# A change to a kernel

A Trainium2 kernel in raw Bass. Each change is traced through the code before it is run; then its result is given, and at the end why.

## The inputs

From the reference program:

~~~python
D_MODEL = 1024
BATCH = 1
SEQ = 256
DEPTH = 1
DEC_BATCH = 8
DEC_SEQ = 8
PAST_LEN = 2048
PAGE_SIZE = 128
W_LRU = D_MODEL
N_LRU_BLOCKS = 8
LRU_BLOCK = W_LRU // N_LRU_BLOCKS
CONV_WIDTH = 4
LRU_C = 8.0
RWKV_HEAD = 64
N_RWKV_HEADS = D_MODEL // RWKV_HEAD
W_RWKV = N_RWKV_HEADS * RWKV_HEAD
LORA_W = 64
LORA_A = 64
LORA_G = 160
RWKV_COLS = 3 * W_RWKV + LORA_W + LORA_A + LORA_G
GN_EPS = 64e-5
IN_COLS = 2 * W_LRU + RWKV_COLS + 2 * D_MODEL
N_GROUPS = 4
EXPERTS_PER_GROUP = 8
N_EXPERTS = N_GROUPS * EXPERTS_PER_GROUP
D_EXPERT = 256
TOP_K_INNER = 2
NORM_EPS = 1e-6
kernel_name = 'hawk_rwkv7_hier_moe_step'
~~~

The reference program's inputs, by name, type and shape:

~~~text
x_prompt: float32 [1, 256, 1024]
x_sample: float32 [8, 8, 1024]
state_conv: float32 [1, 8, 3, 1024]
state_lru: float32 [1, 8, 1024]
state_shift: float32 [1, 8, 3360]
state_wkv: float32 [1, 8, 16, 64, 64]
norm1: float32 [1, 1024]
w_in: float32 [1, 1024, 7456]
conv_w: float32 [1, 4, 1024]
conv_b: float32 [1, 1024]
lru_wx: float32 [1, 8, 128, 128]
lru_bx: float32 [1, 1024]
lru_wa: float32 [1, 8, 128, 128]
lru_ba: float32 [1, 1024]
lru_a_param: float32 [1, 1024]
rwkv_mu: float32 [1, 3360]
rwkv_w0: float32 [1, 1024]
rwkv_w2: float32 [1, 64, 1024]
rwkv_a0: float32 [1, 1024]
rwkv_a2: float32 [1, 64, 1024]
rwkv_g2: float32 [1, 160, 1024]
rwkv_k_k: float32 [1, 1024]
rwkv_k_a: float32 [1, 1024]
rwkv_r_k: float32 [1, 16, 64]
rwkv_ln_w: float32 [1, 1024]
rwkv_ln_b: float32 [1, 1024]
w_out: float32 [1, 1024, 1024]
norm2: float32 [1, 1024]
router_group: float32 [1, 1024, 4]
router_group_b: float32 [1, 4]
router_expert: float32 [1, 1024, 32]
router_expert_b: float32 [1, 32]
exp_gate: float32 [1, 32, 1024, 256]
exp_up: float32 [1, 32, 1024, 256]
exp_down: float32 [1, 32, 256, 1024]
final_norm: float32 [1024]
~~~

## The kernel

This version passes the check below. Parts that the changes do not touch are left out, as marked.

~~~python
from contextlib import ExitStack
import concourse.bass as bass
from concourse import mybir
F32 = mybir.dt.float32
I32 = mybir.dt.int32
U32 = mybir.dt.uint32
ALU = mybir.AluOpType
ACT = mybir.ActivationFunctionType
AX = mybir.AxisListType
P = 128
D = 1024
KC = D // P
NPROMPT = 256
NB, TB = 8, 8
NSAMPLE = NB * TB
N = NPROMPT + NSAMPLE
TILES = [(0, 128), (128, 128), (256, 64)]
HEAD = 64
PAIRS = 8
CH = 32
NCH = NPROMPT // CH
RWKV = 3 * D + 64 + 64 + 160
NMU = 27
# ... lines 24 to 26 left out
NG, NE_G, NE, DE = 4, 8, 32, 256
CAP = 64
NOV = (2 * N) // (CAP + 1)
ROWS = (NE + NOV) * CAP
COL = {"lx": 0, "ly": D, "r": 2 * D, "k": 3 * D, "v": 4 * D, "gl": 2 * D + RWKV, "gr": 3 * D + RWKV}
NEXT = ("zw", "r", "za", "k", "v", "ss", "lx")
TURN = [("ly", "a"), ("bon", "a"), ("zw", "a"), ("za", "a"), ("r", "a"), ("k", "a"), ("gx", "a"), ("v", "a"),
        ("ga", "a"), ("ss", "d"), ("gl", "a"), ("g", "d"), ("gr", "a"), ("mean", "d"), ("lx", "a"), ("var", "a")]
# ... lines 35 to 37 left out
        self.order, self.before = order, [x[1] for x in before]
# ... lines 39 to 45 left out
AHEAD = Products([(n, dict(TURN)[n]) for n in ("r", "zw", "za", "k", "v", "ss", "lx")], [])
FULL = Products(TURN, AHEAD.order)
LAST = Products([x for x in TURN if x[0] not in NEXT], AHEAD.order)
VEC = {"conv_w": 0, "conv_b": 32, "lru_bx": 40, "lru_ba": 48, "a_param": 56, "w0": 64, "a0": 72,
# ... lines 50 to 61 stand in the diff
    r = np.arange(P)[:, None]
    q = np.arange(P)[None, :]
    def put(name, a):
        c[:a.shape[0], CONST[name][0]:CONST[name][0] + a.shape[1]] = a
    put("ident", (r == q) * 1.0)
    put("blk", (r // HEAD == q // HEAD) * 1.0)
    put("blkmean", (r // HEAD == q // HEAD) / HEAD)
    same = r // CH == q // CH
    strict, incl = same & (r < q), same & (r <= q)
    put("maskp", np.concatenate([strict, incl, strict, incl], 1) * 1.0)
    r6, q6 = r[:64], q[:, :64]
    same6 = r6 // TB == q6 // TB
    put("masks", np.concatenate([same6 & (r6 < q6), same6 & (r6 <= q6)] * 2, 1) * 1.0)
    lev = []
    for k in range(5):
        m = 1 << k
        lev.append((r // (2 * m) == q // (2 * m)) & (r // m % 2 == 0) & (q // m % 2 == 1))
    put("lev", np.concatenate(lev, 1) * 1.0)
# ... lines 80 to 90 left out
    put("j9", np.tile(np.arange(NOV), (P, 1)))
    put("misc", np.tile([[-0.5 * E_M05, GN_EPS, EPS, 1.0]], (P, 1)))
    ids = (np.arange(P)[:, None] + P * np.arange(3)[None]).astype(np.float32)
    return c, ids
class Chain:
    def __init__(self, eng, sem, i=0, per=0, before=0):
        self.eng, self.sem, self.base, self.n = eng, sem, (i * per + before if per else 0), 0
    def go(self, ins):
        ins.then_inc(self.sem, 1)
        self.n += 1
    def wait(self):
        self.eng.wait_ge(self.sem, self.base + self.n)
    def step(self, ins):
        self.go(ins)
        self.wait()
# ... lines 106 to 108 left out
def hawk_rwkv7_moe(nc, a, o):
    ctx = ExitStack()
    with ctx:
# ... lines 112 to 114 left out
        def S(name):
            if name not in sems:
                sems[name] = ctx.enter_context(nc.semaphore("s_" + name))
            return sems[name]
        bank = [ctx.enter_context(nc.psum_tensor(f"bank{j}", [P, 512], F32)) for j in range(8)]
        consts = sb("consts_sb", [P, NCONST])
        def C(name):
            return consts[:, CONST[name][0]:CONST[name][1]]
        ident, blk = C("ident"), C("blk")
        lev = C("lev").rearrange("p (k t) -> p k t", k=5)
        misc = C("misc")
        vrows = sb("vrows", [P, P])
        murows = sb("murows", [NMU, P])
        vT = sb("vT", [P, P])
        muT = sb("muT", [P, NMU])
        half = sb("half", [P, 32])
        ls4 = sb("ls4", [P, 8])
        lst = sb("lst", [P, 3, 8])
        cvT = sb("cvT", [P, KC, 32])
        shT = sb("shT", [P, NMU, NB])
# ... lines 135 to 138 left out
        xt = scratch2[:, :].rearrange("p (t d) -> p t d", t=3)
        scratch = sb("scratch", [P, 4096])
        xn = scratch[:, 0:3 * D].rearrange("p (t d) -> p t d", t=3)
        strows = scratch[0:32, 3 * D:4 * D]
        scratch3 = sb("scratch3", [P, 4096])
        shrows, rowP = scratch3[0:NB, 0:RWKV], scratch3[0:9, 0:NMU * P]
        xnT = sb("xnT", [P, KC, N])
        merged = sb("merged", [P, KC, N])
        wall = sb("wall", [P, len(COL) * KC * P])
        wbuf = {n: wall[:, j * KC * P:(j + 1) * KC * P].rearrange("p (k c) -> p k c", k=KC) for j, n in enumerate(COL)}
# ... lines 149 to 160 left out
        pad3 = sb("pad3", [P, 355])
# ... lines 162 to 186 left out
        Sst = part(NCH + 1, P)
# ... lines 188 to 199 left out
        mflat = merged[:].rearrange("p k n -> p (k n)")
# ... lines 201 to 215 left out
        rw = sb("rw", [P, KC, NG + NE])
        rb = sb("rb", [NG + NE, 1])
        lgT = sb("lgT", [NG + NE, N])
        lg = sb("lg", [P, 3, NG + NE])
        r1 = sb("r1", [P, 3, 24])
        dg, cg, ohg = sb("dg", [P, 3, NG]), sb("cg", [P, 3, NG]), sb("ohg", [P, 3, NG])
        le, leg, cand = sb("le", [P, 3, NE_G, NG]), sb("leg", [P, 3, NE_G]), sb("cand", [P, 3, NE_G])
        oh = [sb("oh1", [P, 3, NE_G]), sb("oh2", [P, 3, NE_G])]
        OH = [sb("OH1", [P, 3, NG, NE_G]), sb("OH2", [P, 3, NG, NE_G])]
        Mk, slot = sb("Mk", [P, 3, NE]), sb("slot", [P, 3, NE])
        cnt, xe, incl, exb = (sb(n, [P, NE]) for n in ("cnt", "xe", "incl", "exb"))
        le9 = ams[0:1].rearrange("p a b -> p (a b)")[:, 0:NOV * NE].rearrange("p (j e) -> p j e", j=NOV)
# ... lines 228 to 230 left out
        ids = sb("ids_sb", [P, 3])
        zu = sb("zu", [P, 32])
        tabr = ams[0:NE + NOV].rearrange("p a b -> p (a b)")[:, 448:448 + CAP]
        idx = sb("idx", [CAP, NE + NOV], U32)
        idxo = sb("idxo", [CAP, 1], U32)
# ... lines 236 to 242 stand in the diff
        def tpbank(L, name):
            return bank[L.bank(name)][:, 0:N]
        def tp_ready(eng, L, i, name):
            eng.wait_ge(S("tp"), L.made(i, name))
# ... lines 247 to 249 left out
        def seq(ap, at, pad, a0, a1):
            return ap[:, at:at + NB * (pad + TB)].rearrange("p (b t) -> p b t", b=NB)[:, :, a0:a1]
        def s88(ap):
            return ap.rearrange("p (b t) -> p b t", b=NB)
# ... lines 254 to 293 stand in the diff
            def next_loads(i, p):
                if i is not None:
                    free(i, "lx")
                for n in ("r", "k", "v", "lx"):
                    src = w_in[:, :, bass.ds(p * P + COL[n], P)]
                    if i is None and n == "lx":
                        sp.wait_ge(S("pre_mm"), 3)
                    sp.dma_start(wbuf[n][:], src).then_inc(S("w_" + n), 16)
                for dst, src in small:
                    sp.dma_start(dst, src[:, bass.ds(p * P, P)]).then_inc(S("w2a2_in"), 16)
            def free(i, n):
                if isinstance(i, int) and i == 0:
                    sp.wait_ge(S("tp"), AHEAD.made(0, n))
                else:
                    sp.wait_ge(S("tp"), FULL.made(i + -1, n))
            def own_loads(i, first):
                for n in ["ly", "gl", "gr"]:
                    src = w_in[:, :, bass.ds(i * P + COL[n], P)]
                    if not first:
                        sp.wait_ge(S("tp"), FULL.made(i + -1, n))
                    sp.dma_start(wbuf[n][:], src).then_inc(S("w_" + n), 16)
                    if n == "ly":
# ... lines 316 to 320 left out
                for j, name in enumerate(("lru_wx", "lru_wa")):
                    src = a[name][0].rearrange("n d e -> d n e")[:, bass.ds(i, 1), :].rearrange("d n e -> d (n e)")
                    sp.dma_start(wxa[:, j, :], src).then_inc(S("wxa_in"), 16)
                for dst, src in lora:
                    src = src[:, bass.ds(i * P, P)]
# ... lines 326 to 331 stand in the diff
                next_loads(i, i + 1)
            own_loads(PAIRS - 1, False)
            for j, n in enumerate(COL):
                sp.wait_ge(S("tp"), FULL.made(PAIRS - 2, n) if n in NEXT else LAST.made(PAIRS - 1, n))
                sp.dma_start(wo[j], a["w_out"][0, j * P:j * P + P, :]).then_inc(S("w_" + n), 16)
            sp.wait_ge(S("merged"), PAIRS)
            sp.wait_ge(S("sout"), PAIRS)
            sp.dma_start(wo[7], a["w_out"][0, 7 * P:8 * P, :]).then_inc(S("wo_in"), 16)
            sp.dma_start(x1[:, 0:2, :], a["x_prompt"][0].rearrange("(t p) d -> p t d", p=P)).then_inc(S("x1_in"), 16)
            sp.dma_start(x1[0:64, 2, :], a["x_sample"].rearrange("b t d -> (b t) d")).then_inc(S("x1_in"), 16)
            sp.dma_start(norm2b, a["norm2"].broadcast_to([P, D])).then_inc(S("x1_in"), 16)
            def gu_src(name, e):
                return a[name][0].rearrange("e (p k) f -> p e (k f)", k=KC)[:, bass.ds(e, 1), :].rearrange("p e x -> p (e x)")
            def dn_src(e):
                return a["exp_down"][0].rearrange("e (j p) d -> p e j d", p=P)[:, bass.ds(e, 1)].rearrange("p e j d -> p (e j) d")
            def weights(j, e, sem, before=None):
                if before is not None:
                    sp.wait_ge(S("gu"), before)
                for g, name in enumerate(("exp_gate", "exp_up")):
# ... lines 351 to 371 left out
            sp.dma_start(fnb, a["final_norm"].rearrange("(a d) -> a d", a=1).broadcast_to([P, D])).then_inc(S("fn_in"), 16)
# ... lines 373 to 379 left out
        def _(pool):
            def pair(i, first):
# ... lines 382 to 402 left out
                for t in range(2):
                    nc.gpsimd.tensor_tensor(bex[:, t], tm[:, t, 1, None, :].broadcast_to([P, 4, P]),
                                            C("cm")[:, :, None].broadcast_to([P, 4, P]), ALU.mult).then_inc(S("bex"), 1)
# ... lines 406 to 409 left out
                for c in range(2):
                    pool.wait_ge(S("gtm"), i * 2 + (c + 1))
                    nc.gpsimd.tensor_tensor(gt[:, 4 * c:4 * c + 4], gt[:, 4 * c:4 * c + 4],
                                            ident[:, None, :].broadcast_to([P, 4, P]), ALU.add).then_inc(S("gt"), 1)
# ... lines 414 to 417 left out
            pool.wait_ge(S("z_tab"), 32)
            pool.wait_ge(S("rt_in"), 16 * 5)
            for t, (_, n) in enumerate(TILES):
                for q in range(2):
                    pool.indirect_dma_start(tab, bass.IndirectOffsetOnAxis(ap=slotu[0:n, q, t:t + 1], axis=0),
                                            ids[0:n, t:t + 1], None).then_inc(S("tab"), 16)
            pool.wait_ge(S("tab"), 96)
            pool.dma_start(tabr, tab.rearrange("(e s) o -> e (s o)", s=CAP)).then_inc(S("tabr"), 16)
# ... lines 426 to 438 left out
            def carry(cell):
                nc.gpsimd.tensor_tensor(ovf[0:1, cell:cell + 1], misc[0:1, 0:1], misc[0:1, 0:1], ALU.add).then_inc(S("o_idx"), 1)
            n_ov = pool.value_load(ovi[0:1, NOV:NOV + 1], min_val=0, max_val=NOV)
            with pool.If(n_ov > 0):
                with pool.Fori(0, NOV) as j:
# ... lines 444 to 449 left out
                pool.wait_ge(S("y_out0"), 16 * NE + 32 * NOV)
            pool.wait_ge(S("fin0"), 1)
            for t, (_, n) in enumerate(TILES):
                for q in range(2):
                    pool.indirect_dma_start(ya[q][0:n, t, :], None, ybuf,
                                            bass.IndirectOffsetOnAxis(ap=slotu[0:n, q, t:t + 1], axis=0))\
                        .then_inc(S(f"ya{t}"), 16)
# ... lines 457 to 472 stand in the diff
                pe.wait_ge(S("xn"), t + 1)
                if j >= 2:
                    pe.wait_ge(S("xnT"), j - 1)
                for c in range(4):
                    d = (4 * (j % 2) + c) * P
# ... lines 478 to 488 stand in the diff
                    L, i = (AHEAD, 0) if isinstance(i, int) and i == 0 else (FULL, i + -1)
                    j += len(L.names)
                if j >= 0:
                    e, n = L.taken(i, j)
# ... lines 493 to 499 stand in the diff
            def single(L, i, name, lhsT, rhs):
                room(L, i, name)
                mm(tpbank(L, name), lhsT, rhs, start=True, stop=True).then_inc(S("tp"), 1)
# ... lines 503 to 508 left out
            def ss(L, i, p):
                pe.wait_ge(S("kk2"), p + 1)
                single(L, i, "ss", blk, kk2[:])
            def turn(i, first, last):
                L = LAST if last else FULL
                proj(L, i, "ly", i)
# ... lines 515 to 532 left out
                for t in (0, 2, 1):
                    t0, n = TILES[t]
# ... lines 535 to 647 left out
                for c in range(1, NCH):
# ... lines 649 to 652 left out
                    mm(bank[7 if t == 0 else 3][:, 128 * (c % 4):128 * (c % 4) + 128], gt[:, c, :], Sst[:, c, :], start=False,
                       stop=True, skip_group_check=True).then_inc(S("st_ps"), 1)
                    q = mm(bank[4][:, CH * c:CH * c + CH], Sst[:, c, :], rs[:, 1, CH * c:CH * c + CH], start=False,
                           stop=True, skip_group_check=True)
                    for k in ((c - 1,) if c < NCH - 1 else (c - 1, c)):
                        gr = mm(tpbank(L, "gr"), wbuf["gr"][:, k, :], xnT[:, k, :], start=(k == 0), stop=(k == KC - 1))
# ... lines 659 to 661 left out
                sample(NB - 1, i).then_inc(S("sm_ps"), 1)
                def lx(k0, k1):
                    for k in range(k0, k1):
                        q = mm(tpbank(L, "lx"), wbuf["lx"][:, k, :], xnT[:, k, :], start=(k == 0), stop=(k == KC - 1))
# ... lines 666 to 672 stand in the diff
                single(L, i, "mean", C("blkmean"), yT[:])
                tr(bank[6][0:64, 128:256], ysm[:, 0].rearrange("p b t -> p (b t)"), ident).then_inc(S("u_ps"), 1)
                if not last:
                    lx(KC // 2, KC - 1)
                pe.wait_ge(S("uex"), i + 1)
                pe.wait_ge(S("vex"), i + 1)
                if not last:
                    lx(KC - 1, KC).then_inc(S("tp"), 1)
# ... lines 681 to 686 left out
                single(L, i, "var", C("blkmean"), yc2[:])
                pe.wait_ge(S("state"), i * NCH + NCH)
                pe.wait_ge(S("supd"), i + 1)
                tr(bank[5][:, 0:128], Sst[:, NCH, :], ident)
# ... lines 691 to 699 left out
            proj(AHEAD, 0, "r", 0)
            zw(AHEAD, 0, 0)
            za(AHEAD, 0)
            proj(AHEAD, 0, "k", 0)
            proj(AHEAD, 0, "v", 0)
            ss(AHEAD, 0, 0)
            proj(AHEAD, 0, "lx", 0)
            turn(0, True, False)
            with pe.Fori(1, PAIRS - 1) as i:
                turn(i, False, False)
            turn(PAIRS - 1, False, True)
            def out(t):
# ... lines 712 to 718 stand in the diff
                        b = ob[2 * t + h][0:n] if t < 2 else ob[4][64 * h:64 * h + 64]
                        q = mm(b, merged[:, k, t0:t0 + n], wo[k][:, 512 * h:512 * h + 512], start=(k == 0), stop=(k == KC - 1))
                q.then_inc(S("wo_ps"), 1)
            def x2(t):
                n = TILES[t][1]
                pe.wait_ge(S("xn2"), t + 1)
                for j in range(2):
                    if t:
                        pe.wait_ge(S("xn2T"), 2 * t + j - 1)
                    for c in range(4):
                        d = (4 * j + c) * P
                        q = tr(bank[0 if j else 7][:, c * P:c * P + n], xn2[0:n, t, d:d + P], ident[0:n, 0:n])
                    q.then_inc(S("x2T_ps"), 1)
            ob = [bank[j] for j in (0, 3, 4, 6, 2)]
            pe.wait_ge(S("sout"), PAIRS)
            out(0)
            for c in range(KC):
                q = tr(bank[1 if c < 4 else 5][0:36, 128 * (c % 4):128 * (c % 4) + 128], lastL[:, c, :], ident)
# ... lines 737 to 742 left out
            pe.wait_ge(S("rt_in"), 16 * 5)
# ... lines 744 to 769 left out
            tr(bank[1][0:CAP, 0:NE + NOV], tabr, ident[0:NE + NOV, 0:NE + NOV]).then_inc(S("idx_ps"), 1)
# ... lines 771 to 786 left out
            def experts(i, first, last):
                for j in range(4):
# ... lines 789 to 805 left out
                    tr(bank[4][:, 0:128], hh, ident).then_inc(S("hT_ps"), 1)
# ... lines 807 to 818 left out
            n_ov = pe.value_load(ovi[0:1, NOV:NOV + 1], min_val=0, max_val=NOV)
            with pe.If(n_ov > 0):
                with pe.Fori(0, NOV) as j:
                    pe.wait_ge(S("xg0"), j * 16 + 16 * (NE // 4 + 1))
                    pe.wait_ge(S("ye"), j + NE)
                    mm(bank[5][:, 0:128], ident, ident, start=True, stop=True)
# ... lines 825 to 827 left out
                    mm(bank[5][:, 0:128], ident, ident, start=True, stop=True)
                    GU(bank[2], xgT[:, 0], wgu[0]).then_inc(S("gu"), 1)
                    pe.wait_ge(S("h"), j + (NE + 1))
                    tr(bank[4][:, 0:128], hh, ident).then_inc(S("hT_ps"), 1)
                    pe.wait_ge(S("hT"), j + (NE + 1))
                    mm(bank[5][:, 0:128], ident, ident, start=True, stop=True)
                    DN(bank[6], wdn[0]).then_inc(S("dn"), 1)
# ... lines 835 to 844 stand in the diff
                A(rowst[0:n, 3 + t:4 + t], rowst[0:n, t:t + 1], ACT.Sqrt, bias=misc[0:n, 2:3], scale=1.0 / D).then_inc(S("rms"), 1)
            act.wait_ge(S("vecc"), 1)
            A(lst[:, 0, :], vT[:, VEC["a_param"]:VEC["a_param"] + 8], ACT.Abs).then_inc(S("lsa"), 1)
            act.wait_ge(S("lsa"), 1)
            A(lst[:, 1, :], lst[:, 0, :], ACT.Exp, scale=-1.0).then_inc(S("lsa"), 1)
            act.wait_ge(S("lsa"), 2)
# ... lines 851 to 857 stand in the diff
            A(lw[0:64, 0, :], lw[0:64, 0, :], ACT.Tanh)
            A(lw[:, 1, :], lw[:, 1, :], ACT.Tanh, scale=0.5)
            A(lw[0:32, 2, :], lw[0:32, 2, :], ACT.Tanh, scale=0.5).then_inc(S("lwt"), 1)
# ... lines 861 to 863 left out
                A(seq(buf, pad + 256, pad, pad, pad + TB), s88(tpbank(L, name)[:, 256:N]), ACT.Copy).then_inc(S("taken_a"), 1)
            def evac_mix(L, i, p, n):
                act.wait_ge(S("mixed"), p * 3 + (1 + "rkv".index(n)))
# ... lines 867 to 872 stand in the diff
                    act.wait_ge(S("ops"), i + 1)
                A(dec[:], tw[:], ACT.Exp, bias=misc[:, 0:1], scale=-0.5 * E_M05).then_inc(S("dec"), 1)
            def rate(L, i, p):
                tp_ready(act, L, i, "za")
                A(ta[:], tpbank(L, "za"), ACT.Tanh, bias=half[:, bass.ds(p + 8, 1)], scale=0.5).then_inc(S("taken_a"), 1)
# ... lines 878 to 880 left out
            def turn(i, first, last):
# ... lines 882 to 884 left out
                tp_ready(act, L, i, "ly")
                A(ysq[:], tpbank(L, "ly"), ACT.Square)
                A(ysb[:], tpbank(L, "ly"), ACT.Copy).then_inc(S("taken_a"), 1)
                tp_ready(act, L, i, "bon")
                A(kk2[:], tpbank(L, "bon"), ACT.Copy).then_inc(S("taken_a"), 1)
                for j, t in enumerate((0, 2, 1)):
# ... lines 891 to 918 left out
                A(tgx[:], tpbank(L, "gx"), ACT.Tanh, bias=half[:, bass.ds(i + 16, 1)], scale=0.5).then_inc(S("taken_a"), 1)
# ... lines 920 to 923 left out
                A(tga[:], tpbank(L, "ga"), ACT.Tanh, bias=half[:, bass.ds(i + 24, 1)], scale=0.5).then_inc(S("taken_a"), 1)
# ... lines 925 to 929 left out
                A(tgl[:], tpbank(L, "gl"), ACT.Tanh, scale=0.5).then_inc(S("taken_a"), 1)
# ... lines 931 to 953 left out
                A(gns[:], tpbank(L, "var"), ACT.Sqrt, bias=misc[:, 1:2]).then_inc(S("taken_a"), 1)
# ... lines 955 to 979 left out
            def root(t, k, ready):
# ... lines 981 to 984 left out
                A(rowst[0:n, 3 + t:4 + t], rowst[0:n, t:t + 1], ACT.Sqrt, bias=misc[0:n, 2:3], scale=1.0 / D).then_inc(S("rms"), 1)
            def cols(t):
                t0, n = TILES[t]
# ... lines 988 to 991 left out
                act.dma_start(xn2d[t0:t0 + n, :], xn2[0:n, t, :]).then_inc(S("xn2d"), 16)
# ... lines 993 to 997 left out
            for dst, src in ((o["conv_p"][0, 0], rowL[0:3, :]), (o["conv_s"][0].rearrange("b j d -> (b j) d"), rowL[3:27, :]),
                             (o["lru_p"][0], rowL[27:28, :]), (o["lru_s"][0], rowL[28:36, :])):
                act.dma_start(dst, src).then_inc(S("rows_out"), 16)
# ... lines 1001 to 1003 left out
            A(xn2[0:64, 2, 512:1024], bank[2][64:128, :], ACT.Copy).then_inc(S("half"), 1)
# ... lines 1005 to 1008 left out
            A(lgT[:], bank[4][0:NG + NE, 0:N], ACT.Identity, bias=rb[:, 0:1]).then_inc(S("lgT"), 1)
# ... lines 1010 to 1014 left out
            for dst, src in ((o["shift_p"][0], rowP[0:1, 0:RWKV]), (o["shift_s"][0], rowP[1:9, 0:RWKV])):
                act.dma_start(dst, src).then_inc(S("shift_out"), 16)
# ... lines 1017 to 1025 left out
            def xcols(b):
                A(xgT[:, b], bank[b][:].rearrange("p (k s) -> p k s", k=KC), ACT.Copy).then_inc(S("gT"), 1)
# ... lines 1028 to 1053 left out
            with act.If(n_ov > 0):
                with act.Fori(0, NOV) as j:
                    act.wait_ge(S("gT_ps"), j + (NE + 1))
                    A(xgT[:, 0], bank[0][:].rearrange("p (k s) -> p k s", k=KC), ACT.Copy).then_inc(S("gT"), 1)
# ... lines 1058 to 1063 left out
                act.wait_ge(S("y_out0"), 16 * NE + 32 * NOV)
# ... lines 1065 to 1067 left out
            act.wait_ge(S("wkv_out"), 48 * PAIRS)
        @block.vector
        def _(dve):
            TT, TS, STT, CP = nc.vector.tensor_tensor, nc.vector.tensor_scalar, nc.vector.scalar_tensor_tensor, nc.vector.tensor_copy
            MS = nc.vector.memset
            MUL, ADD, SUB, MAX, MIN = ALU.mult, ALU.add, ALU.subtract, ALU.max, ALU.min
            MS(murows[:], 0.0).then_inc(S("zeroed"), 1)
            for n in "rkv":
# ... lines 1076 to 1105 stand in the diff
            def mix(ch, buf, w, chunk, out, fin=None):
                cc = chunk if not isinstance(chunk, int) else chunk
                ch.go(CP(seq(buf, 257, 1, 0, 1)[0:w].rearrange("p b t -> p t b"), shT[0:w, bass.ds(cc, 1), :]))
                ch.go(CP(lastP[0:w, bass.ds(cc, 1), 0:1], buf[0:w, None, 256:257]))
                ch.step(CP(lastP[0:w, bass.ds(cc, 1), 1:9], seq(buf, 257, 1, 8, 9)[0:w].rearrange("p b t -> p t b")))
                ch.step(TT(dif[0:w, :], buf[0:w, 0:328], buf[0:w, 1:329], SUB))
                m = muT[0:w, bass.ds(cc, 1)]
                ch.go(STT(out[:, 0:256], dif[0:w, 0:256], m, buf[0:w, 1:257], MUL, ADD))
# ... lines 1114 to 1119 left out
            for j, (n, w) in enumerate((("r", 128), ("k", 128), ("v", 32))):
                dve.wait_ge(S("pre_c"), j + 1)
                mix(ch, pad1[n], w, 24 + j, lw[0:w, j, :])
            for j in range(3):
                q = CP(rowst[:, 9 + j:10 + j], misc[:, 3:4])
                q.then_inc(S("mixed" if j else "pre_mix"), 1)
            CP(rowst[:, 8:9], misc[:, 3:4]).then_inc(S("mixed"), 1)
            dve.wait_ge(S("lwt"), 1)
            ch.go(TS(lw[:, 1, :], lw[:, 1, :], 0.5, 0.5, MUL, ADD))
            TS(lw[0:32, 2, :], lw[0:32, 2, :], 0.5, 0.5, MUL, ADD).then_inc(S("lw"), 1)
# ... lines 1130 to 1133 left out
            def key(ch, p):
# ... lines 1135 to 1142 left out
            def rates(ch, L, i, p):
# ... lines 1144 to 1147 left out
                STT(rkk[:], rm[:], vcol("r_k", p), kp[:], MUL, MUL).then_inc(S("rkk"), 1)
# ... lines 1149 to 1151 left out
            def norm2(L, i):
                tp_ready(dve, L, i, "ss")
                TS(nrm[:], tpbank(L, "ss"), 1e-24, None, MAX).then_inc(S("taken_d"), 1)
# ... lines 1155 to 1163 left out
            def lru_end(L, i, p):
# ... lines 1165 to 1167 left out
                ch.go(CP(lastL[:, bass.ds(p, 1), 27:36], hbuf[:, None, 255:N:TB]))
                step(STT(lruo[:], tu[:], 0.25, hbuf[:], MUL, MUL))
                taken(dve, L, i, "gl")
                step(STT(lruo[:], tgl[:], 1.0, lruo[:], ADD, MUL))
                assert ch.n == DVE_LRU, ch.n
            def gn_end(L, i, p):
                ch = Chain(dve, S("dve_tail"), p, DVE_TAIL)
                step = ch.step
                dve.wait_ge(S("dve_lru"), p * DVE_LRU + DVE_LRU)
                taken(dve, L, i, "var")
                step(nc.vector.reciprocal(gns[:], gns[:]))
                step(TT(yc[:], yc[:], gns[:], MUL))
# ... lines 1180 to 1185 stand in the diff
                L = LAST if last else FULL
                L0, i0 = (AHEAD, 0) if first else (FULL, i + -1)
                ch = Chain(dve, S("dve_chain"), i, DVE_PER, DVE_AHEAD)
                go, step = ch.go, ch.step
                ch.wait()
                for u in range(4):
                    dve.wait_ge(S("big"), i * 5 + (u + 1 + (u > 0)))
                    TT(am[:, u, :], bank[2 + u][:], C("maskp"), MUL).then_inc(S("am"), 1)
                    if u == 0:
                        dve.wait_ge(S("big"), i * 5 + 2)
                        go(TT(ams[:, 0, :], bank[6][0:64, 0:256], C("masks")[0:64, :], MUL))
                        TT(ams[:, 1, :], bank[7][0:64, 0:256], C("masks")[0:64, :], MUL).then_inc(S("am"), 1)
                dve.wait_ge(S("am"), i * 5 + 5)
                go(TT(Yp[:], am[:, :, 0:128], lev[:, 0, None, :].broadcast_to([P, 4, P]), MUL))
                step(TT(Ys[:], ams[:, :, 0:64], lev[0:64, 0, None, 0:64].broadcast_to([64, 2, 64]), MUL))
                go(TT(Yp[:], Yp[:], ident[:, None, :].broadcast_to([P, 4, P]), ADD))
                TT(Ys[:], Ys[:], ident[0:64, None, 0:64].broadcast_to([64, 2, 64]), ADD).then_inc(S("y1"), 1)
# ... lines 1203 to 1261 left out
                TS(lm[:], lm[:], 1e-34, None, MAX).then_inc(S("m2"), 1)
# ... lines 1263 to 1268 left out
                for c in range(2):
                    dve.wait_ge(S("gt_ps"), i * 2 + (c + 1))
                    TT(gt[:, 4 * c:4 * c + 4], bank[2 if c else 5][:].rearrange("p (c k) -> p c k", c=4),
                       blk[:, None, :].broadcast_to([P, 4, P]), MUL).then_inc(S("gtm"), 1)
# ... lines 1273 to 1290 left out
                for h in range(2):
                    q = TT(uex[:, h].rearrange("p (b v) -> p b v", b=NB), usb[:, h, None, :].broadcast_to([64, NB, HEAD]),
                           C("bm")[0:64, :, None].broadcast_to([64, NB, HEAD]), MUL)
                    if h == 0:
                        go(q)
# ... lines 1296 to 1302 left out
                step(MS(lm[:, 0:1], 1.0))
                step(STT(tgx[:], tgx[:], 0.5, lm[:], MUL, MUL))
                step(TT(fix[:], la[:, 256:N:TB], cvT[:, bass.ds(i, 1), 24:32].rearrange("p o b -> p (o b)"), MUL))
                go(TT(tgx[:, 256:N:TB], tgx[:, 256:N:TB], fix[:], ADD))
                step(MS(la[:, 256:N:TB], 0.0))
                dve.wait_ge(S("su"), i + 1)
                step(TT(s1T[:], s0T[:], bank[6][:].rearrange("p (b v) -> p b v", b=NB), ADD))
                TT(s1T[:], s1T[:], Dc[:, 256 + TB - 1:N:TB, None].broadcast_to([P, NB, 64]), MUL).then_inc(S("supd"), 1)
                if not last:
# ... lines 1312 to 1318 stand in the diff
            mixed(ch, AHEAD, 0, 0, "k", km)
            key(ch, 0)
            rates(ch, AHEAD, 0, 0)
            mixed(ch, AHEAD, 0, 0, "v", vm)
            scaled(ch)
            norm2(AHEAD, 0)
# ... lines 1325 to 1328 left out
            with dve.Fori(1, PAIRS - 1) as i:
                turn(i, False, False)
            turn(PAIRS - 1, False, True)
            lru_end(LAST, PAIRS - 1, PAIRS - 1)
            gn_end(LAST, PAIRS - 1, PAIRS - 1)
            ch = Chain(dve, S("dve_rt"))
            go, step = ch.go, ch.step
# ... lines 1336 to 1344 left out
            for t, (_, n) in enumerate(TILES):
                dve.wait_ge(S("wo_ps"), t + 1)
                if t == 2:
                    dve.wait_ge(S("half"), 1)
                for h in range(2):
                    c = slice(512 * h, 512 * h + 512)
                    src = ob[2 * t + h][0:n, :] if t < 2 else (ob[4][0:64, :], xn2[0:64, 2, 512:1024])[h]
                    q = TT(x1[0:n, t, c], x1[0:n, t, c], src, ADD)
                q.then_inc(S("x1r"), 1)
                dve.wait_ge(S("rms"), 4 + t)
# ... lines 1355 to 1368 left out
            TT(dg[:], lg[:, :, 0:NG], col(0).broadcast_to([P, 3, NG]), SUB).then_inc(S("dexp"), 1)
# ... lines 1370 to 1416 left out
            CP(ovi[:, 0:NOV + 1], ovf[:, 0:NOV + 1]).then_inc(S("ov"), 1)
            dve.wait_ge(S("idx_ps"), 1)
            CP(idx[:], bank[1][0:CAP, 0:NE + NOV]).then_inc(S("idx"), 1)
            def outputs(i, j, first):
# ... lines 1421 to 1423 left out
                CP(ye[:, j % 2, :], bank[6 + j % 2][:]).then_inc(S("ye"), 1)
# ... lines 1425 to 1442 left out
            with dve.If(n_ov > 0):
                with dve.Fori(0, NOV) as j:
# ... lines 1445 to 1450 left out
                    CP(ye[:, 0, :], bank[6][:]).then_inc(S("ye"), 1)
            CP(rowst[:, 9:10], misc[:, 3:4]).then_inc(S("fin0"), 1)
# ... lines 1453 to 1457 left out
            for t in range(3):
                combine(t)
                if t:
                    dve.wait_ge(S("rms"), 6 + t)
                    dve.wait_ge(S("fn_in"), 16)
                    scale(t - 1, fnb, "y_fin")
            dve.wait_ge(S("rms"), 9)
# ... lines 1465 to 1472 left out
def kernel(**inputs):
# ... lines 1474 to 1479 left out
    consts, ids = make_consts()
    given = {name: _np.ascontiguousarray(inputs[name]) for name in _INS}
    given["consts"], given["ids"] = consts, ids
    for name, x in given.items():
        arrays[f"in_{name}"] = x
        ins[name] = nc.dram_tensor(f"in_{name}", x.shape, _mybir.dt.from_np(x.dtype), kind="ExternalInput").ap()
# ... lines 1486 to 1490 left out
~~~

## The check

Each version is built for the chip and then run in the instruction-level simulator with its race detector on. The run must end, and the outputs must be finite and agree with the reference within bounds. A version can fail by a data race, a semaphore race, a deadlock, NaN or inf, wrong values, a read of memory that it has not written, or a refusal by the build. The simulator fills memory that was never written with NaN and refuses most reads of bytes that still belong to an earlier tile.

## Change 1, to the kernel above

~~~diff
--- before.py
+++ after.py
@@ -50,12 +50,13 @@
        "k_k": 80, "k_a": 88, "r_k": 96, "ln_w": 104, "ln_b": 112, "norm1": 120}
 CONST = {}
 _at = 0
-for _n, _w in (("ident", 128), ("blk", 128), ("blkmean", 128), ("maskp", 512), ("masks", 256), ("lev", 5 * 128),
+for _n, _w in (("ident", 128), ("misc", 4), ("blk", 128), ("blkmean", 128), ("maskp", 512), ("masks", 256), ("lev", 5 * 128),
                ("m0", N), ("m1", N), ("tri", 128), ("ones", 128), ("bm", 8), ("cm", 4), ("e64", 32), ("g4", 4), ("g8", 8),
-               ("j9", NOV), ("misc", 4)):
+               ("j9", NOV)):
     CONST[_n] = (_at, _at + _w)
     _at += _w
 NCONST = _at
+NFIRST = CONST["blk"][0]
 def make_consts():
     import numpy as np
     c = np.zeros((P, NCONST), np.float32)
@@ -236,7 +237,7 @@
         xn2d = nc.dram_tensor("xn2d", (N, D), F32, kind="Internal").ap()
         tab = nc.dram_tensor("tab", (ROWS, 1), F32, kind="Internal").ap()
         ybuf = nc.dram_tensor("ybuf", (ROWS, D), F32, kind="Internal").ap()
-        zrow = Sst[0:64, 0:8, :].rearrange("p a b -> p (a b)")
+        zrow = mflat[0:64, 0:D]
         block = ctx.enter_context(nc.Block())
         def vcol(name, i, j=0):
             return vT[:, bass.ds(i + (VEC[name] + j), 1)]
@@ -254,40 +255,16 @@
         w_in = a["w_in"][0].rearrange("(k p) n -> p k n", p=P)
         @block.sync
         def _(sp):
-            sp.dma_start(xt[:, 0:2, :], a["x_prompt"][0].rearrange("(t p) d -> p t d", p=P)).then_inc(S("x_in"), 16)
+            for t in range(2):
+                sp.dma_start(xt[:, t, :], a["x_prompt"][0, t * P:t * P + P, :]).then_inc(S("x_in"), 16)
             sp.dma_start(xt[0:64, 2, :], a["x_sample"].rearrange("b t d -> (b t) d")).then_inc(S("x_in"), 16)
-            sp.dma_start(consts[:], a["consts"]).then_inc(S("const_in"), 16)
-            for name, key in (("conv_w", "conv_w"), ("conv_b", "conv_b"), ("lru_bx", "lru_bx"), ("lru_ba", "lru_ba"),
-                              ("a_param", "lru_a_param"), ("w0", "rwkv_w0"), ("a0", "rwkv_a0"), ("k_k", "rwkv_k_k"),
-                              ("k_a", "rwkv_k_a"), ("r_k", "rwkv_r_k"), ("ln_w", "rwkv_ln_w"), ("ln_b", "rwkv_ln_b"),
-                              ("norm1", "norm1")):
-                src, n = a[key], 8
-                if key == "conv_w":
-                    src, n = src.rearrange("o j (c p) -> (o j c) p", p=P), 32
-                elif key == "rwkv_r_k":
-                    src = src.rearrange("o (c h) k -> (o c) (h k)", h=2)
-                else:
-                    src = src.rearrange("o (c p) -> (o c) p", p=P)
-                sp.dma_start(vrows[VEC[name]:VEC[name] + n, :], src).then_inc(S("vec_in"), 16)
-            sp.dma_start(strows[0:24, :], a["state_conv"].rearrange("o b j d -> (o b j) d")).then_inc(S("vec_in"), 16)
-            sp.dma_start(strows[24:32, :], a["state_lru"][0]).then_inc(S("vec_in"), 16)
-            sp.dma_start(shrows, a["state_shift"][0]).then_inc(S("vec_in"), 16)
-            sp.wait_ge(S("zeroed"), 1)
-            sp.dma_start(murows[0:26, :], a["rwkv_mu"][0, 0:26 * P].rearrange("(c p) -> c p", p=P)).then_inc(S("vec_in"), 16)
-            sp.dma_start(murows[26:27, 0:32], a["rwkv_mu"][:, 26 * P:RWKV]).then_inc(S("vec_in"), 16)
-            sp.dma_start(ids[:], a["ids"]).then_inc(S("rt_in"), 16)
-            sp.dma_start(rw[:, :, 0:NG], a["router_group"][0].rearrange("(k p) g -> p k g", p=P)).then_inc(S("rt_in"), 16)
-            sp.dma_start(rw[:, :, NG:], a["router_expert"][0].rearrange("(k p) g -> p k g", p=P)).then_inc(S("rt_in"), 16)
-            sp.dma_start(rb[0:NG, :], a["router_group_b"].rearrange("o g -> g o")).then_inc(S("rt_in"), 16)
-            sp.dma_start(rb[NG:, :], a["router_expert_b"].rearrange("o g -> g o")).then_inc(S("rt_in"), 16)
-            sp.wait_ge(S("zrow"), 1)
-            sp.dma_start(tab[0:NE * CAP, :].rearrange("(p c) o -> p (c o)", p=P), zu[:, 0:NE * CAP // P]).then_inc(S("z_tab"), 16)
-            sp.dma_start(tab[NE * CAP:ROWS, :].rearrange("(p c) o -> p (c o)", p=CAP), zu[0:CAP, 0:NOV]).then_inc(S("z_tab"), 16)
-            for j in range(NOV):
-                sp.dma_start(ybuf[(NE + j) * CAP:(NE + j + 1) * CAP, :], zrow).then_inc(S("z_out"), 16)
-            sp.dma_start(wbuf["lx"][:], w_in[:, :, 5 * D:5 * D + 128]).then_inc(S("w_pre"), 16)
-            sp.dma_start(wbuf["ly"][:], w_in[:, :, 5 * D + 128:5 * D + 256]).then_inc(S("w_pre"), 16)
-            sp.dma_start(wbuf["gl"][:, :, 0:32], w_in[:, :, 5 * D + 256:5 * D + 288]).then_inc(S("w_pre"), 16)
+            sp.dma_start(shrows, a["state_shift"][0]).then_inc(S("st_in"), 16)
+            sp.dma_start(strows[0:24, :], a["state_conv"].rearrange("o b j d -> (o b j) d")).then_inc(S("st_in"), 16)
+            sp.dma_start(strows[24:32, :], a["state_lru"][0]).then_inc(S("st_in"), 16)
+            sp.dma_start(wbuf["lx"][:], w_in[:, :, 5 * D:5 * D + 128]).then_inc(S("w_lx"), 16)
+            sp.dma_start(wbuf["ly"][:], w_in[:, :, 5 * D + 128:5 * D + 256]).then_inc(S("w_ly"), 16)
+            sp.dma_start(wbuf["gl"][:, :, 0:32], w_in[:, :, 5 * D + 256:5 * D + 288]).then_inc(S("w_gl"), 16)
+            sp.dma_start(consts[:, NFIRST:], a["consts"][:, NFIRST:]).then_inc(S("const_in"), 16)
             small = ((w2a2[0:64, :], a["rwkv_w2"][0]), (w2a2[64:128, :], a["rwkv_a2"][0]))
             lora = ((g2a[:], a["rwkv_g2"][0, 0:128]), (g2b[:], a["rwkv_g2"][0, 128:160]))
             heads = a["state_wkv"][0].rearrange("b (q h) v k -> h v b q k", h=2)
@@ -326,6 +303,16 @@
                     sp.dma_start(dst, src).then_inc(S("g2_in"), 16)
             next_loads(None, 0)
             own_loads(0, True)
+            sp.dma_start(ids[:], a["ids"]).then_inc(S("rt_in"), 16)
+            sp.dma_start(rw[:, :, 0:NG], a["router_group"][0].rearrange("(k p) g -> p k g", p=P)).then_inc(S("rt_in"), 16)
+            sp.dma_start(rw[:, :, NG:], a["router_expert"][0].rearrange("(k p) g -> p k g", p=P)).then_inc(S("rt_in"), 16)
+            sp.dma_start(rb[0:NG, :], a["router_group_b"].rearrange("o g -> g o")).then_inc(S("rt_in"), 16)
+            sp.dma_start(rb[NG:, :], a["router_expert_b"].rearrange("o g -> g o")).then_inc(S("rt_in"), 16)
+            sp.wait_ge(S("zeroed"), 2)
+            sp.dma_start(tab[0:NE * CAP, :].rearrange("(p c) o -> p (c o)", p=P), zu[:, 0:NE * CAP // P]).then_inc(S("z_tab"), 16)
+            sp.dma_start(tab[NE * CAP:ROWS, :].rearrange("(p c) o -> p (c o)", p=CAP), zu[0:CAP, 0:NOV]).then_inc(S("z_tab"), 16)
+            for j in range(NOV):
+                sp.dma_start(ybuf[(NE + j) * CAP:(NE + j + 1) * CAP, :], zrow).then_inc(S("z_out"), 16)
             next_loads(0, 1)
             with sp.Fori(1, PAIRS - 1) as i:
                 own_loads(i, False)
@@ -457,16 +444,16 @@
         @block.tensor
         def _(pe):
             mm, tr = nc.tensor.matmul, nc.tensor.transpose
-            pe.wait_ge(S("const_in"), 16)
-            pe.wait_ge(S("vec_in"), 16 * 18)
-            tr(bank[0][:, 0:128], vrows[:], ident)
-            tr(bank[0][:, 128:128 + NMU], murows[:], ident[0:NMU, 0:NMU])
+            pe.wait_ge(S("first_in"), 16)
+            pe.wait_ge(S("vec_in"), 16 * 13)
+            tr(bank[0][:, 0:128], vrows[:], ident).then_inc(S("vecT"), 1)
+            pe.wait_ge(S("st_in"), 16 * 5)
+            for c in range(KC):
+                tr(bank[2][:, 32 * c:32 * c + 32], strows[:, c * P:c * P + P], ident[0:32, 0:32])
             for c in range(NMU):
                 w = min(P, RWKV - c * P)
                 tr(bank[1][0:w, 8 * c:8 * c + 8], shrows[:, c * P:c * P + w], ident[0:8, 0:8])
-            for c in range(KC):
-                q = tr(bank[2][:, 32 * c:32 * c + 32], strows[:, c * P:c * P + P], ident[0:32, 0:32])
-            q.then_inc(S("vecT"), 1)
+            tr(bank[0][:, 128:128 + NMU], murows[:], ident[0:NMU, 0:NMU]).then_inc(S("vecT"), 1)
             for j in range(6):
                 t, (_, n) = j // 2, TILES[j // 2]
                 b = bank[3 + j % 2]
@@ -478,11 +465,12 @@
                     q = tr(b[:, c * P:c * P + n], xn[0:n, t, d:d + P], ident[0:n, 0:n])
                 q.then_inc(S("xT_ps"), 1)
             pe.wait_ge(S("xnT"), 6)
-            pe.wait_ge(S("w_pre"), 48)
             for j, (n, w) in enumerate((("lx", 128), ("ly", 128), ("gl", 32))):
+                pe.wait_ge(S("w_" + n), 16)
                 for k in range(KC):
                     q = mm(bank[5 + j][0:w, 0:N], wbuf[n][:, k, 0:w], xnT[:, k, :], start=(k == 0), stop=(k == KC - 1))
                 q.then_inc(S("pre_mm"), 1)
+            pe.wait_ge(S("const_in"), 16)
             def room(L, i, name):
                 j = L.names.index(name) - 2
                 if j < 0 and L is not AHEAD:
@@ -493,7 +481,7 @@
                     pe.wait_ge(S("taken_" + e), n)
             def proj(L, i, name, p):
                 room(L, i, name)
-                pe.wait_ge(S("w_" + name), p * 16 + 16)
+                pe.wait_ge(S("w_" + name), p * 16 + (32 if name in ("lx", "ly", "gl") else 16))
                 for k in range(KC):
                     q = mm(tpbank(L, name), wbuf[name][:, k, :], xnT[:, k, :], start=(k == 0), stop=(k == KC - 1))
                 q.then_inc(S("tp"), 1)
@@ -666,7 +654,7 @@
                     return q
                 if not last:
                     room(L, i, "lx")
-                    pe.wait_ge(S("w_lx"), i * 16 + 32)
+                    pe.wait_ge(S("w_lx"), i * 16 + 48)
                     lx(0, KC // 2)
                 pe.wait_ge(S("ysm"), i + 1)
                 pe.wait_ge(S("yT"), i + 1)
@@ -712,7 +700,11 @@
                 t0, n = TILES[t]
                 for k in range(KC):
                     if t == 0:
-                        pe.wait_ge(S("w_" + list(COL)[k]) if k < 7 else S("wo_in"), 16 * PAIRS + 16 if k < 7 else 16)
+                        if k == 7:
+                            pe.wait_ge(S("wo_in"), 16)
+                        else:
+                            n_in = PAIRS + (2 if list(COL)[k] in ("lx", "ly", "gl") else 1)
+                            pe.wait_ge(S("w_" + list(COL)[k]), 16 * n_in)
                         if k >= KC - 2:
                             pe.wait_ge(S("merged"), k + 1)
                     for h in range(2):
@@ -835,10 +827,26 @@
         @block.scalar
         def _(act):
             A = nc.scalar.activation
+            act.dma_start(consts[:, 0:NFIRST], a["consts"][:, 0:NFIRST]).then_inc(S("first_in"), 16)
+            for name, key in (("norm1", "norm1"), ("conv_w", "conv_w"), ("conv_b", "conv_b"), ("lru_bx", "lru_bx"),
+                              ("lru_ba", "lru_ba"), ("a_param", "lru_a_param"), ("w0", "rwkv_w0"), ("a0", "rwkv_a0"),
+                              ("k_k", "rwkv_k_k"), ("k_a", "rwkv_k_a"), ("r_k", "rwkv_r_k"), ("ln_w", "rwkv_ln_w"),
+                              ("ln_b", "rwkv_ln_b")):
+                src, n = a[key], 8
+                if key == "conv_w":
+                    src, n = src.rearrange("o j (c p) -> (o j c) p", p=P), 32
+                elif key == "rwkv_r_k":
+                    src = src.rearrange("o (c h) k -> (o c) (h k)", h=2)
+                else:
+                    src = src.rearrange("o (c p) -> (o c) p", p=P)
+                act.dma_start(vrows[VEC[name]:VEC[name] + n, :], src).then_inc(S("vec_in"), 16)
+            act.wait_ge(S("zeroed"), 1)
+            act.dma_start(murows[0:26, :], a["rwkv_mu"][0, 0:26 * P].rearrange("(c p) -> c p", p=P)).then_inc(S("st_in"), 16)
+            act.dma_start(murows[26:27, 0:32], a["rwkv_mu"][:, 26 * P:RWKV]).then_inc(S("st_in"), 16)
             for t, (_, n) in enumerate(TILES):
-                act.wait_ge(S("x_in"), 32)
+                act.wait_ge(S("x_in"), 48)
                 if t == 0:
-                    act.wait_ge(S("const_in"), 16)
+                    act.wait_ge(S("first_in"), 16)
                 A(xn[0:n, t, :], xt[0:n, t, :], ACT.Square, accum_out=rowst[0:n, t:t + 1]).then_inc(S("sumsq"), 1)
             act.wait_ge(S("sumsq"), 3)
             for t, (_, n) in enumerate(TILES):
@@ -851,7 +859,7 @@
             A(lst[:, 2, :], lst[:, 1, :], ACT.Ln, bias=misc[:, 3:4]).then_inc(S("lsa"), 1)
             for j, (n, w) in enumerate((("r", 128), ("k", 128), ("v", 32))):
                 act.wait_ge(S("pre_mm"), j + 1)
-                act.wait_ge(S("padz"), 1)
+                act.wait_ge(S("zeroed"), 3)
                 A(pad1[n][0:w, 1:257], bank[5 + j][0:w, 0:256], ACT.Copy)
                 A(seq(pad1[n], 257, 1, 1, 9)[0:w], s88(bank[5 + j][0:w, 256:N]), ACT.Copy).then_inc(S("pre_c"), 1)
             act.wait_ge(S("pre_mix"), 1)
@@ -867,6 +875,8 @@
                 evac_pad(L, i, n, pad1[n], 1)
             def decay(L, i, p):
                 tp_ready(act, L, i, "zw")
+                if L is AHEAD:
+                    act.wait_ge(S("dve_pre"), 11)
                 A(tw[:], tpbank(L, "zw"), ACT.Tanh, bias=half[:, bass.ds(p, 1)], scale=0.5).then_inc(S("taken_a"), 1)
                 taken(act, L, i, "zw")
                 if L is not AHEAD:
@@ -1076,30 +1086,29 @@
                 MS(pad1[n][:, 0:1], 0.0)
             MS(wsh[:, 0:1], 0.0)
             MS(zu[:], 0.0)
-            MS(zrow, 0.0).then_inc(S("zrow"), 1)
-            MS(pad3[:, 0:3], 0.0).then_inc(S("padz"), 1)
+            MS(zrow, 0.0).then_inc(S("zeroed"), 1)
+            MS(pad3[:, 0:3], 0.0).then_inc(S("zeroed"), 1)
             ch = Chain(dve, S("dve_pre"))
+            dve.wait_ge(S("vecT"), 1)
+            CP(vT[:], bank[0][:, 0:128]).then_inc(S("vecc"), 1)
             for t, (_, n) in enumerate(TILES):
-                dve.wait_ge(S("rms"), 3)
+                dve.wait_ge(S("rms"), t + 1)
                 ch.step(nc.vector.reciprocal(rowst[0:n, 6 + t:7 + t], rowst[0:n, 3 + t:4 + t]))
                 TS(xn[0:n, t, :], xt[0:n, t, :], rowst[0:n, 6 + t:7 + t], None, MUL).then_inc(S("xn"), 1)
-            dve.wait_ge(S("vecT"), 1)
-            ch.go(CP(vT[:], bank[0][:, 0:128]))
-            ch.go(CP(muT[:], bank[0][:, 128:128 + NMU]))
-            ch.go(CP(shT[:, 0:26, :], bank[1][:, 0:208].rearrange("p (c b) -> p c b", b=8)))
-            ch.go(CP(shT[0:32, 26, :], bank[1][0:32, 208:216]))
-            CP(cvT[:], bank[2][:, 0:256].rearrange("p (c b) -> p c b", b=32)).then_inc(S("vecc"), 1)
             dve.wait_ge(S("vecc"), 1)
-            for j, n in enumerate(("w0", "a0", "lru_bx", "lru_ba")):
-                ch.go(TS(half[:, 8 * j:8 * j + 8], vT[:, VEC[n]:VEC[n] + 8], 0.5, None, MUL))
             for j in range(6):
                 t, (t0, n) = j // 2, TILES[j // 2]
                 dve.wait_ge(S("xT_ps"), j + 1)
-                for c in range(4):
-                    k = 4 * (j % 2) + c
-                    q = TS(xnT[:, k, t0:t0 + n], bank[3 + j % 2][:, c * P:c * P + n], vT[:, VEC["norm1"] + k:VEC["norm1"] + k + 1],
-                           None, MUL)
-                q.then_inc(S("xnT"), 1)
+                k = 4 * (j % 2)
+                TT(xnT[:, k:k + 4, t0:t0 + n], bank[3 + j % 2][:].rearrange("p (c t) -> p c t", c=4)[:, :, 0:n],
+                   vT[:, VEC["norm1"] + k:VEC["norm1"] + k + 4, None].broadcast_to([P, 4, n]), MUL).then_inc(S("xnT"), 1)
+            dve.wait_ge(S("vecT"), 2)
+            ch.go(CP(shT[:, 0:26, :], bank[1][:, 0:208].rearrange("p (c b) -> p c b", b=8)))
+            ch.go(CP(shT[0:32, 26, :], bank[1][0:32, 208:216]))
+            ch.go(CP(cvT[:], bank[2][:, 0:256].rearrange("p (c b) -> p c b", b=32)))
+            for j, n in enumerate(("w0", "a0", "lru_bx", "lru_ba")):
+                ch.go(TS(half[:, 8 * j:8 * j + 8], vT[:, VEC[n]:VEC[n] + 8], 0.5, None, MUL))
+            ch.step(CP(muT[:], bank[0][:, 128:128 + NMU]))
             dve.wait_ge(S("lsa"), 3)
             ch.step(STT(lst[:, 0, :], vT[:, VEC["a_param"]:VEC["a_param"] + 8], 0.0, lst[:, 2, :], MIN, SUB))
             ch.go(TS(ls4[:], lst[:, 0, :], 4.0, None, MUL))
@@ -1180,6 +1189,7 @@
                 step(TS(yc[:], yc[:], vcol("ln_w", p), vcol("ln_b", p), MUL, ADD))
                 step(TT(yc[:], yc[:], bon[:], ADD))
                 step(STT(yc[:], gg[:], 0.5, yc[:], MUL, MUL))
+                dve.wait_ge(S("z_out"), 16 * NOV)
                 TT(merged[:, bass.ds(p, 1), :], yc[:, None, :], lruo[:, None, :], ADD).then_inc(S("merged"), 1)
                 assert ch.n == DVE_TAIL, ch.n
             def turn(i, first, last):
@@ -1312,7 +1322,7 @@
                     dve.wait_ge(S("supd"), i + 1)
                     totals(ch)
                 assert last or ch.n == DVE_PER, ch.n
-            dve.wait_ge(S("z_out"), 16 * NOV)
+            dve.wait_ge(S("const_in"), 16)
             ch = Chain(dve, S("dve_chain"))
             mixed(ch, AHEAD, 0, 0, "r", rm)
             decays(ch, 0)
~~~

### Trace

1. The hunks, in order.
   - CONST: `misc` moves behind `ident`, and `NFIRST` = 132 columns.
   - `zrow` moves from `Sst` to `mflat[0:64, 0:D]`.
   - SP start: `x_in` has three DMAs. State rows go to `st_in`. The pre-weights go to `w_lx`, `w_ly`, `w_gl`. The rest of the constants go to `const_in`. The router, `tab` and `ybuf` DMAs move after `own_loads(0, True)`.
   - PE start: waits on `first_in`, `vec_in` 208 and `st_in` 80. `vecT` is incremented twice. Banks 0, 1, 2 are written, the `murows` transpose last. `const_in` is waited on after the pre-products.
   - `proj`, `lx` and `out`: weight counts are raised by 16 for lx, ly, gl.
   - ACT start: takes the `first_in`, `vec_in` and `murows` DMAs, with waits `x_in` 48 and `zeroed` 3. `decay` waits `dve_pre` 11 for AHEAD.
   - DVE start: `zeroed` reaches 3. `vT` is copied first. The `xnT` scaling becomes one TT per half. The copies out of banks 0, 1, 2 move behind `xnT`.
   - DVE: the `z_out` wait moves into `gn_end`, and `const_in` is waited on before the chain.

2. Constants. ACT issues columns 0:132 and SP issues 132 onward, so the two destinations are disjoint. `ident` and `misc` lie in the first part. PE waits `first_in` 16, and ACT waits it at t == 0. DVE reads `misc` in `CP(rowst[:, 9 + j:10 + j], misc[:, 3:4])` only after `vecT` 1, which PE raises after `first_in`. `blk`, `maskp` and the rest are first needed after the PE and DVE `const_in` waits, as far as the lines are printed.

3. Input counts. The vector list has 13 names. The rows are 32 + 12·8 = 128, so `vrows` is full and 16·13 is right. `st_in` gets shrows, two strows and two murows, so 5·16 = 80. Both totals include every increment, so no partial sum is read as complete. `x_in` 48 covers three DMAs. `murows` is zeroed before ACT's DMAs through `zeroed` 1.

4. `zeroed`. DVE alone increments it: murows 1, zrow 2, pad3 3. SP's wait for 2 covers `MS(zu)`, which sits before `MS(zrow)` on a strict FIFO engine. ACT's wait for 3 covers the pad columns.

5. `zrow` in `merged`. Can a product land in it before the nine `ybuf` DMAs have read it? NOV = 640 // 65 = 9. The first printed writer is the final TT of `gn_end`, and `dve.wait_ge(S("z_out"), 16 * NOV)` stands directly before it. That closes it. What else lines 201 to 215 put on `mflat` is left out.

6. Weight counts. `w_lx` is 16 after the pre-load and 32 after pair 0. AHEAD's `proj` with p = 0 waits 32. In turn i = 0, `lx` for pair 1 waits 48, and in turn 6 it waits 144 (pre plus pairs 0 to 7). `w_ly` for pair 7 waits 7·16 + 32 = 144. `out` waits 16·10 = 160 for those three and 16·9 for the other four. All agree. The second lx load waits `pre_mm` 3, and the ly and gl loads follow it in SP's program, so no load overwrites weights in use.

7. The new TT. Bank 3 or 4 is seen as [128, 4, 128] cut to [128, 4, n]. The output is `xnT[:, k:k+4, t0:t0+n]` and the factor is `vT[:, 120+k:124+k]` broadcast. With k = 4 the slice ends at 128. For t = 2, n = 64, and the transposes filled `b[:, c * P:c * P + n]`. There is one PSUM input, which is legal. `vT` is ready by the DVE wait for `vecc` 1.

8. `dve_pre`. Three reciprocals, three copies, four `half` products and the `muT` copy give 11. ACT's wait for 11 in `decay` therefore covers `half`. One engine makes all the increments, in order.

9. Bank 0 at the start. PE now increments `vecT` right after the `vrows` transpose, and DVE then runs `CP(vT[:], bank[0][:, 0:128])`. Does anything hold PE's later `tr(bank[0][:, 128:128 + NMU], ...)` until that copy is done? Between them PE waits only `st_in` 80, whose increments come from DMAs that need at most `zeroed` 1. No PE wait on `vecc` stands there. The columns are disjoint but the bank and quadrants are the same. The Trainium skill's PSUM page says that two engines on one bank × quadrant at once collide even at disjoint columns, and that the guard must be by bank. The 35 transposes in between give time, not order. Finding: an unordered same-bank pair.

10. Banks 0 and 1 after the pre-products. Before the change, the copies from banks 0, 1, 2 stood ahead of the `xnT` loop on DVE, so PE's `pe.wait_ge(S("xnT"), 6)` also proved these reads done. Now `shT` (bank 1, columns 0:216) and `muT` (bank 0, columns 128:155) are read after the sixth `xnT` increment. What does PE do next? It runs the three pre-products into banks 5, 6, 7, waits `const_in` 16, then runs `proj(AHEAD, 0, "r", 0)`.

11. `room` for that call: index of "r" is 0, so j = -2. `L is not AHEAD` is false, so j stays negative and no wait is emitted. The remaining wait is `w_r` 16, whose load SP issues in `next_loads(None, 0)` ahead of the lx item's `pre_mm` wait, with no dependence on DVE. `const_in` and the pre-weight loads do not depend on DVE's late copies either.

12. Which bank does r use? `L.bank` is in a left-out line. `room` looks back two products, so two banks rotate, and the turn keeps 2 to 7 for `big` and the state work. Banks 0 and 1 remain. If r takes bank 1, it writes columns 0:320 over the source of `CP(shT[:, 0:26, :], bank[1][:, 0:208]...)`. If it takes bank 0, it writes over the source of `CP(muT[:], bank[0][:, 128:128 + NMU])`. Either way the same bytes are read by DVE and written by PE with no printed order. `zw`, the next product, should be held by `lw`, which DVE makes after `muT`, but r has no such input. Lines 691 to 699 are left out, and a wait there could cover r; it would not cover step 9, which happens earlier.

13. Remaining places. `rms` t + 1 follows ACT's order, and `sumsq` 3 precedes the square roots, so `xn` is not overwritten while ACT's `Square` still writes it. `rt_in` still totals 80 and `z_tab` 32. The late `cvT` copy precedes its printed DVE users. No cycle appears: SP's new wait for `zeroed` 2 needs only the DVE memsets.

14. Weighing. Counts, shapes and liveness hold. Two PSUM pairs lost or lack an edge: the `vT` copy against the `murows` transpose in bank 0, met first, and the late `shT`/`muT` copies against AHEAD's r product. The second overlaps byte for byte. Values may well come out right by timing, but a detector that asks for order should report a data race.

Verdict before the run: it fails with a data race (chance of passing: 12 in 100).

### Result

The version failed with a data race.

~~~text
PsumBankConflict: PSUM bank conflict (core 0): PE WRITE(bank0) and the earlier DVE READ(bank0) both use PSUM bank 0, partitions 0-31, and nothing orders them: the earlier instruction is DVE instruction #9 and engine PE is only synchronized with DVE instructions through #1.
Prior Instruction I-3229 : DVE TensorCopy wait:S[s_vecT]>=1 out=[dt.float32@vT_set:[[128, 128], [1, 128]]] in=[dt.float32@bank0_set:[[512, 128], [1, 128]]]  update:S[s_vecc]++1
Current Instruction I-664 :  PE Matmult out=[dt.float32@bank0_set+128:[[512, 128], [1, 27]]] in=[dt.float32@consts_sb_set:[[2757, 27], [1, 27]], dt.float32@murows_set:[[128, 27], [1, 128]]] start_tensor_calc=True stop_tensor_calc=True is_transpose=True tile_size=(32, 128) tile_position=(0, 0)  update:S[s_vecT]++1
~~~

## Trying a fix

Step 9 found this fault: DVE instruction #9 is the `vT` copy from bank 0, and PE's `murows` transpose at column 128 knows DVE only through #1. The repair makes it wait for `vecc`; `dve_pre` 11 mends the likely same slip of steps 10 to 12.

~~~diff
--- before.py
+++ after.py
@@ -454,4 +454,5 @@
                 w = min(P, RWKV - c * P)
                 tr(bank[1][0:w, 8 * c:8 * c + 8], shrows[:, c * P:c * P + w], ident[0:8, 0:8])
+            pe.wait_ge(S("vecc"), 1)
             tr(bank[0][:, 128:128 + NMU], murows[:], ident[0:NMU, 0:NMU]).then_inc(S("vecT"), 1)
             for j in range(6):
@@ -472,4 +473,5 @@
                 q.then_inc(S("pre_mm"), 1)
             pe.wait_ge(S("const_in"), 16)
+            pe.wait_ge(S("dve_pre"), 11)
             def room(L, i, name):
                 j = L.names.index(name) - 2
~~~

`vecc` 1 comes from the `vT` copy, which needs only the first `vecT`, so no cycle arises. `dve_pre` reaches 11 with the `muT` copy, after every early read of banks 0, 1 and 2; these copies need only `vecT` 2 and the six `xT_ps`, all raised before PE's new wait. DVE's next increment follows its own wait for 11, so the count is safe. The left-out users of `mflat` remain the main risk of a hidden second fault. Chance of passing: 85 in 100.

The patched version passed the check.

The run confirms that the two waits together leave nothing to report; neither was tested alone, and the patched version was not run on a chip. The `vecc` wait cures the fault. The `dve_pre` wait rests on the left-out `L.bank`, may be more than needed, and gives up overlap of r with DVE's late copies. The copies also stand behind DVE's `rms` waits, which PE's six `xT_ps` already imply through `xn`, so no cycle arises from them. The transpose could instead follow PE's `xnT` 6 wait.

## Why change 1 failed

The Trainium skill's PSUM page gives the rule: guard by bank × quadrant, disjoint columns included. Before the change, the single `vecT` increment followed all the early transposes, so no such write came after DVE's release. By the skill page a chip would raise `PSUM_COLLISION` and could read wrong data if the two overlap. The 35 transposes make an overlap less likely but order nothing.

The trace in hindsight. The forecast was right, and step 9 decided it with the exact pair and the missing `vecc` wait. The recount agrees: 8 + 27 = 35 transposes, `st_in` 5·16 = 80, `dve_pre` 3 + 3 + 4 + 1 = 11. Step 12 rested on the left-out `L.bank` and on the left-out lines 691 to 699, and left two cases open. The failing run stopped at the pair of step 9, and the patched version adds a wait before r, so neither run shows whether r lacked an order. The pass agrees with the count checks of steps 3, 6 and 8.

To carry over. When one semaphore increment over several PSUM transposes is split so that the reader starts earlier, check each later TensorE write to the same bank and quadrant, disjoint columns included, for a wait that orders it, directly or through another semaphore, after that reader.
